# A change to a kernel

A Trainium2 kernel in raw Bass. Each change is traced through the code before it is run; then its result is given, and at the end why.

## The inputs

From the reference program:

~~~python
D_MODEL = 1024
BATCH = 1
SEQ = 256
DEPTH = 2
GRID_W = 64
CTX_LEN = 256
N_MIXERS = 3
D_FF = 4 * D_MODEL
DEEPNORM_ALPHA = (2 * DEPTH) ** 0.25
DEEPNORM_BETA = (8 * DEPTH) ** -0.25
LN_EPS = 1e-5
RMS_EPS = 1e-6
GLA_HEADS = 4
GLA_DK = D_MODEL // 2
GLA_DV = D_MODEL
GLA_HK = GLA_DK // GLA_HEADS
GLA_HV = GLA_DV // GLA_HEADS
GLA_RANK = 16
GLA_GATE_NORM = 16.0
GLA_CHUNK = 64
GLA_IN = 2 * GLA_DK + 2 * GLA_DV + 2 * GLA_RANK
SSD_DI = 2 * D_MODEL
SSD_HEADDIM = 64
SSD_HEADS = SSD_DI // SSD_HEADDIM
SSD_GROUPS = 8
SSD_REP = SSD_HEADS // SSD_GROUPS
SSD_STATE = 128
SSD_CONV = 5
SSD_CHUNK = 64
SSD_GN = SSD_GROUPS * SSD_STATE
SSD_CONV_DIM = SSD_DI + 2 * SSD_GN
SSD_IN = SSD_DI + SSD_CONV_DIM + 2 * SSD_HEADS
HY_ORDER = 2
HY_SHORT = 3
HY_EMB = 33
HY_FW = 64
HY_DECAY_TARGET = 1e-2
HY_FAST_DECAY = 0.3
HY_SLOW_DECAY = 1.5
HY_FILTER_GAIN = 0.05
HEAD_DIM = 64
N_SLOTS = D_MODEL // HEAD_DIM
CONV_CH = D_MODEL // 2
CONV_W = 3
NA_HEADS = N_SLOTS // 2
NA_ROWS = 8
def setup_inputs(seed=0):
    out = dict(first_inputs(seed))
    for name, value in second_inputs(seed + 1).items():
        if name != "x":
            out[name + "_2"] = value
    return out
def setup_inputs(seed=0):
    import zlib
    import numpy as np
    out = dict(_drawn_inputs(seed))
    spreads = {}
    factors = {'gla_b_a2': 3.145,
     'gla_norm': 6.79,
     'ssd_conv_b': 6.527,
     'ssd_d': 5.824,
     'ssd_norm': 6.71,
     'ev_q_g_2': 8.0,
     'ev_k_g_2': 8.0,
     'ev_rpb_2': 8.0,
     'od_cq_g_2': 8.0,
     'od_ck_g_2': 8.0,
     'od_sink_2': 8.0,
     'od_dq_g_2': 8.0,
     'od_dk_g_2': 8.0,
     'od_lam_q2_2': 8.0,
     'od_lam_k2_2': 8.0,
     'od_subln_g_2': 4.792}
    for name, (base, spread) in spreads.items():
        noise = np.random.default_rng([zlib.crc32(name.encode()), seed]).standard_normal(out[name].shape)
        drawn = base * np.exp(spread * noise) if base else spread * noise
        out[name] = jnp.asarray(drawn.astype(out[name].dtype))
    for name, factor in factors.items():
        out[name] = (out[name] * factor).astype(out[name].dtype)
    return out
~~~

## The kernel

This version passes the check below. Parts that the changes do not touch are left out, as marked.

~~~python
from contextlib import ExitStack
import itertools
import math
import numpy as np
import concourse.bass as bass
from concourse import mybir
F32 = mybir.dt.float32
ALU = mybir.AluOpType
ACT = mybir.ActivationFunctionType
AX = mybir.AxisListType
P = 128
EXP_LN = "natural_log_exp_and_others"
D = 1024
KD = D // P
LAT = 256
CTX = 256
TOK = LAT + CTX
ROWS, GRID = 4, 64
ALPHA = 4 ** 0.25
LN_EPS, RMS_EPS = 1e-5, 1e-6
NBANK = 6
SLOTS = 4
# ... lines 23 to 25 left out
C_ID, C_TRIF, C_TRIB, C_ONE, C_HALF, C_COL, C_FLIP, C_IOTA, C_RANK, C_CAP = 0, 128, 256, 384, 512, 640, 704, 832, 960, 968
# ... lines 27 to 66 left out
    def __init__(self, sem):
        self.sem, self.made, self.seen = sem, 0, {}
    def given(self):
        self.made += 1
        return self.sem, 1
    def taken(self, who, n=1):
        self.seen[who] = self.seen.get(who, 0) + n
        return self.sem, self.seen[who]
    def passed(self, who, n=1):
        self.seen[who] = self.seen.get(who, 0) + n
class Chain:
    def __init__(self, eng, sem):
        self.eng, self.sem, self.n = eng, sem, 0
# ... lines 80 to 83 left out
    def wait(self, n=None):
        self.eng.wait_ge(self.sem, self.n if n is None else n)
class Banks:
    def __init__(self, banks, full, free):
        self.banks, self.full_sem, self.free_sem, self.base = banks, full, free, 0
        self.count = len(free)
    def __getitem__(self, i):
        return self.banks[(self.base + i) % self.count]
    def empty(self, pe, i):
        g = self.base + i
        if g >= self.count:
            pe.wait_ge(self.free_sem[g % self.count], g // self.count)
        return self.banks[g % self.count]
    def full(self, eng, i):
        eng.wait_ge(self.full_sem, self.base + i + 1)
        return self.banks[(self.base + i) % self.count]
    def freed(self, eng, i):
        g = self.base + i
        eng.wait_ge(self.free_sem[g % self.count], g // self.count + 1)
    def release(self, eng, i):
        eng.drain().then_inc(*self.free(i))
    def free(self, i):
        return self.free_sem[(self.base + i) % self.count], 1
class Weights:
    def __init__(self, slots, landed):
        self.slots, self.landed, self.plan, self.done = slots, landed, [], []
        self.dmas = [0] * SLOTS
    def block(self, pe, pieces, kt):
        n = len(self.plan)
        self.plan.append((pieces, kt))
        self.dmas[n % SLOTS] += len(pieces)
        pe.wait_ge(self.landed[n % SLOTS], 16 * self.dmas[n % SLOTS])
        return self.view(n)
# ... lines 117 to 122 left out
        count = sum(len(self.plan[m][0]) for m in range(n % SLOTS, n + 1, SLOTS))
# ... lines 124 to 126 left out
        pieces, kt = self.plan[n]
        cols = sum(p.shape[-1] for p in pieces)
        return self.slots[n % SLOTS][:, 0:kt * cols].rearrange("p (k c) -> p k c", k=kt)
    def used(self, sem, count):
        self.done.append((sem, count))
class Ring:
    def __init__(self, landed):
        self.landed, self.dmas = landed, [0] * len(landed)
        self.plan, self.done, self.vacant, self.second_pass = [], [], {}, None
    def lay(self, parts):
        self.parts, self.at = parts, (0, 0)
# ... lines 138 to 141 left out
        self.at = part, off + size
        return self.parts[part][0], self.parts[part][1][:, off:off + size], off, off + size
    def block(self, pe, pieces, kt):
        n = len(self.plan)
        at = self.place(kt * sum(p.shape[-1] for p in pieces))
        self.plan.append((pieces, kt, at))
        self.dmas[n % len(self.landed)] += len(pieces)
        pe.wait_ge(self.landed[n % len(self.landed)], 16 * self.dmas[n % len(self.landed)])
        return self.view(n)
    def view(self, n):
        return self.plan[n][2][1].rearrange("p (k c) -> p k c", k=self.plan[n][1])
    def used(self, sem, count):
        self.done.append((sem, count))
# ... lines 155 to 165 left out
def build(nc, I, out, stop=None):
    ctx = ExitStack()
    with ctx:
        def sb(name, shape):
            return ctx.enter_context(nc.sbuf_tensor(name, shape, F32))
        def sem(name):
            return ctx.enter_context(nc.semaphore(name))
        const = sb("const", [P, C_KEPT])
        hT = sb("hT", [P, KD, TOK])
        uT = sb("uT", [P, KD, TOK])
        slot_store = sb("slot", [P, SLOTS * SLOT])
# ... lines 177 to 181 left out
        rstds = [rstd_pair[:, i, :] for i in range(2)]
        eps_cols = sb("eps", [P, 2])
        eps_col = {LN_EPS / ALPHA ** 2: eps_cols[:, 0:1], RMS_EPS: eps_cols[:, 1:2]}
# ... lines 185 to 190 left out
        one = const[:, C_ONE:C_ONE + P]
        half = const[:, C_HALF:C_HALF + P]
        full_sem = sem("products")
        free_sem = [sem(f"bank_free{i}") for i in range(NBANK)]
        W = Weights(slots, [sem(f"weights_landed{i}") for i in range(SLOTS)])
        signals = {}
        BLOCKS = 11
        R = Ring([sem(f"rows_landed{i}") for i in range(BLOCKS)])
        def S(name):
            if name not in signals:
                signals[name] = Signal(sem(name))
            return signals[name]
# ... lines 203 to 236 left out
        def vc(name, i=0):
            return VT[:, col[name] + i:col[name] + i + 1]
# ... lines 239 to 258 left out
            def pe(self, pe, B):
                pass
            def act(self, act, B, ch):
                pass
            def dve(self, dve, B, ch):
                pass
            def pool(self, pool, B, ch):
                pass
        def dve_link(ch, ins):
            n = ch(ins)
            ch.wait(n)
# ... lines 270 to 467 left out
        late_guest = (rooms(arena_at(16384, D), arena_at(17408, D)), condition_rows(arena_at(18432, 2 * D), both_sides))
        early_guest = (rooms(arena_at(12288, D), arena_at(13312, D)),
                       condition_rows(arena_at(14336, 2 * D), [(0, 0), (0, 1)]))
        hidden_guest = (rooms(arena_at(19456, D), arena_at(20480, D)),
# ... lines 472 to 477 left out
        class AdaGuest:
            written = None
            def __init__(self, quarters, places, room=late_guest, skip=0, stop=None, done=()):
# ... lines 481 to 517 left out
            def begin(self, act):
                for blk, s in self.needed():
                    act.dma_start(self.rows[blk, s], conditions[2 * blk + s].rearrange("(a c) -> a c", a=2).partition_broadcast(P))\
                       .then_inc(rows_landed, 16)
                for n in range(min(ROOMS, self.total)):
                    self.load(act, n)
            def loads(self, act, place):
# ... lines 525 to 532 left out
            def sums(self, dve, ch, place):
                for n, s in self.sum_at.get(place, ()):
                    blk, layer, f, sides = self.items[n]
# ... lines 536 to 560 left out
        def snaked(ap, rev):
            g = ap.rearrange("p (r two c) -> p r two c", two=2, c=GRID)
            return g[:, :, 0, :], (g[:, :, 1, ::-1] if rev else g[:, :, 1, :])
        def modulate_lat(act, k, src, scale, bias, snake):
            kw = dict(scale=scale[:, k, 0:1], bias=bias[:, k, 0:1])
# ... lines 566 to 571 left out
        def modulate_ctx(dve, k, src, scale, bias):
            dve.tensor_scalar(uT[:, k, LAT:TOK], src[:, k, LAT:TOK], scale[:, k, 1:2], bias[:, k, 1:2], ALU.mult,
                              ALU.add).then_inc(*S("u_ctx").given())
# ... lines 575 to 595 left out
        class Norm:
            def __init__(self, ln, m, q, T, snake, rms=False):
                self.ln, self.m, self.q, self.T, self.snake, self.rms = ln, m, q, T, snake, rms
                self.sides = 2 if T == TOK and not rms else 1
                self.products = 1 if ln is None else 2 + rms
                self.at, self.acc, self.sq = KD, n_acc, rl
            def tile(self, eng, B, k):
                B.freed(eng, k)
            def scale_bias(self):
                if self.ln is None or self.rms:
                    return shift_scale(self.m, self.q)
                return fold[:, 0, :, :], fold[:, 1, :, :]
            def dve_begin(self, dve, ch):
# ... lines 609 to 620 left out
            def act_tile(self, act, B, k):
# ... lines 622 to 625 left out
                dst = self.acc[1] if k == 0 else self.sq[k % 2]
                act.activation(dst[:, 0:T], hT[:, k, 0:T], ACT.Square).then_inc(*S("nsq").given())
            def dve_tile(self, dve, B, ch, k):
# ... lines 629 to 642 left out
                    dve.wait_ge(S("sq_used").sem, S("sq_used").made)
            def pe(self, pe, B):
# ... lines 645 to 647 left out
                if self.ln is not None:
                    total = B.empty(pe, i)
                    pe.matmul(total[:, 0:T], one, self.acc[0][:, 0:T], start=True, stop=False)
                    i += 1
                squares = B.empty(pe, i)
# ... lines 653 to 669 left out
            def root(self, act, ch, src, T, **kw):
                ch.wait(ch(act.activation(rstds[0][:, 0:T], src, ACT.Ln, **kw)))
                act.activation(rstds[0][:, 0:T], rstds[0][:, 0:T], ACT.Exp, scale=-0.5).then_inc(*S("root").given())
            def dve_end(self, dve, B, ch):
# ... lines 674 to 679 left out
                mean, var = self.acc[0][:, 0:T], self.acc[1][:, 0:T]
# ... lines 681 to 695 left out
                    dve.tensor_tensor(hT[:, k, 0:T], hT[:, k, 0:T], r[:, 0:T], ALU.mult).then_inc(*S("normed").given())
# ... lines 697 to 699 left out
                        dve.wait_ge(S("normed").sem, S("normed").made)
# ... lines 701 to 705 left out
            def dve_rms(self, dve, ch, T):
                for k in range(KD):
                    dve.tensor_tensor(uT[:, k, 0:T], hT[:, k, 0:T], rstds[0][:, 0:T], ALU.mult)\
                       .then_inc(*S("normed").given())
                    if T == TOK:
                        dve.wait_ge(S("normed").sem, S("normed").made)
# ... lines 712 to 721 left out
            def act_end(self, act, B, ch):
# ... lines 723 to 732 left out
                if not self.rms:
                    self.act_modulate(act, hT)
                    act.wait_ge(S("u_lat").sem, S("u_lat").made)
                    for k in range(KD):
                        if self.sides == 2:
                            act.wait_ge(*S("u_ctx").taken("act"))
                        self.affine(act, k)
                    return
                for k in range(KD):
                    act.wait_ge(*S("normed").taken("act"))
                    ch.wait(ch(self.affine(act, k)))
                    act.activation(n_lat[:, k, :], hT[:, k, 0:LAT], ACT.Square).then_inc(*S("lat_squares").given())
# ... lines 745 to 747 left out
                S("u_ctx").passed("act", KD)
            def affine(self, act, k):
                v = hT[:, k, 0:self.T]
                return act.activation(v, v, ACT.Identity, scale=vc("ln_g", self.ln + k), bias=vc("ln_b", self.ln + k))
            def act_modulate(self, act, src):
# ... lines 753 to 758 stand in the diff
                if ready:
                    ready(pe, k)
                ins = pe.matmul(bank[0:m, 0:t1 - t0], w[:, k, c0:c0 + m], x[:, k, t0:t1], start=(k == 0),
                                stop=(k == kt - 1))
                if k == kt - 1:
                    ins.then_inc(full_sem, 1)
        def first_features(pe, B, tiles, T):
# ... lines 766 to 768 left out
            for k in range(KD):
                pe.wait_ge(*S("u_lat").taken("pe"))
                if both:
                    pe.wait_ge(*S("u_ctx").taken("pe"))
# ... lines 773 to 782 left out
        class Residual(Stage):
            products = KD
            def __init__(self, w, x, kt, m, q, T, snake, norm=None, gated=False, ready=None, begun=None, guest=None):
                self.norm, self.gated, self.begun, self.guest = norm, gated, begun, guest
                self.ready = ready or (lambda pe, k: pe.wait_ge(*S("gated").taken("pe")))
# ... lines 788 to 792 left out
            def pe(self, pe, B):
                if self.begun:
                    self.begun.finish(pe, B)
                for c in range(self.per if self.begun else 0, KD, self.per):
                    w = W.block(pe, [self.w[:, c * P:(c + self.per) * P]], self.kt)
                    for j in range(self.per):
                        ready = self.ready if self.joined and c == j == 0 else None
                        feature_major(pe, B, c + j, w, j * P, self.x, self.kt, 0, self.T, ready=ready)
                    W.used(full_sem, B.base + c + self.per)
# ... lines 802 to 805 left out
                    act.wait_ge(S("gla_y").sem, 8)
# ... lines 807 to 816 left out
            def dve(self, dve, B, ch):
# ... lines 818 to 820 left out
                if self.gated:
                    dve.wait_ge(*S("root").taken("dve"))
                for k in range(KD):
# ... lines 824 to 826 left out
                    def add(h, y, s):
                        return dve.scalar_tensor_tensor(out=h, in0=y, scalar=self.m[:, 8 * self.q + k, s:s + 1], in1=h,
                                                        op0=ALU.mult, op1=ALU.add)
# ... lines 830 to 845 left out
                    if self.norm:
                        self.norm.dve_tile(dve, B, ch, k)
                    if self.guest:
                        self.guest.sums(dve, ch, k)
                if self.norm:
# ... lines 851 to 862 stand in the diff
            def both(self, bank):
                return self.part(bank).unsqueeze(2).broadcast_to([P, self.u, 2, self.n])
        class RowTiles(Tiles):
            def __init__(self, v):
                u, n = v.shape[1] // 2, v.shape[2] // 2
                self.u, self.n = u, n
                self.c11, self.c12 = v[:, 0:u, 0:n], v[:, u:2 * u, 0:n]
                self.c21, self.c22 = v[:, 0:u, n:2 * n], v[:, u:2 * u, n:2 * n]
                self.second = v[:, :, n:2 * n].rearrange("p (s u) t -> p u s t", s=2)
# ... lines 872 to 886 stand in the diff
            @staticmethod
            def order(units):
                first = [(q, name) for q in (0, 1) for name in ("11", "12")]
                return first + [(q, name) for q in range(units) for name in Seven.ORDER if (q, name) not in first]
            def token_sum(self, dve, step):
                made = S("token_sums")
                if step > 1:
                    dve.wait_ge(made.sem, made.made)
                out, a, b = {1: (self.t1, self.x12, self.x11), 2: (self.t2, self.x22, self.t1),
                             4: (self.t4, self.t2, self.x21), 3: (self.t3, self.t2, self.x11)}[step]
                dve.tensor_tensor(out, a, b, ALU.subtract).then_inc(*made.given())
# ... lines 898 to 901 left out
            def product(self, pe, bank, w, name, fresh, streamed=None, rows=False):
                if name in ("S1", "S2", "S4", "S3"):
                    pe.wait_ge(*S("weight_sums").taken("pe"))
                if fresh and name in self.TOKENS:
                    pe.wait_ge(*S("token_sums").taken("pe", self.TOKENS[name]))
# ... lines 907 to 919 left out
            def pool(pool, B, w, at):
                made = S("weight_sums")
                a11, a12, a21, a22 = Seven.blocks(w)
                c = a11.shape[2] // 2
                def halves_of(out, x, y, op):
                    pool.tensor_tensor(out[:, :, 0:c], x[:, :, 0:c], y[:, :, 0:c], op)
                    pool.tensor_tensor(out[:, :, c:2 * c], x[:, :, c:2 * c], y[:, :, c:2 * c], op)\
                        .then_inc(*made.given())
                halves_of(a21, a21, a22, ALU.add)
                B.full(pool, at("11"))
                pool.wait_ge(made.sem, made.made)
                halves_of(a11, a21, a11, ALU.subtract)
                B.full(pool, at("12"))
                pool.wait_ge(made.sem, made.made)
# ... lines 934 to 937 left out
            def act(act, B, c, i):
                bank = B.full(act, i)
                act.activation(c.c21, c.part(bank), ACT.Copy).then_inc(*B.free(i))
            @staticmethod
            def dve(dve, B, c, at, name):
# ... lines 943 to 960 left out
                else:
                    B.freed(dve, at("S4"))
                    ins = dve.tensor_tensor(c.second, c.second, c.both(bank), ALU.add)
                ins.then_inc(*B.free(i))
        hidden_stages = []
# ... lines 966 to 980 stand in the diff
                return S("hid_done").sem, self.quads_before + -(-tiles // 4)
            def pe_units(self, pe, B, columns):
# ... lines 983 to 1003 stand in the diff
                for step in (1, 2, 4, 3):
# ... lines 1005 to 1011 stand in the diff
            def tiles(self, q):
                return self.hid[:, 4 * q:4 * q + 4, :]
            def pe(self, pe, B):
                self.pe_units(pe, B, lambda q: self.w1[:, 512 * q:512 * q + 512])
                if self.ctx:
                    pe.wait_ge(S("bias_loads").sem, 16)
                    for k in range(KD):
                        bank = B.empty(pe, 56 + k)
                        for t in range(2):
# ... lines 1021 to 1045 stand in the diff
                    for k in range(KD):
                        bank = B.full(dve, 56 + k)
                        dve.tensor_copy(hT[:, k, LAT:TOK], bank[:, 0:CTX]).then_inc(*B.free(56 + k))
# ... lines 1049 to 1056 stand in the diff
                self.lay(T, nf, 2 * len(self.quad), nf * T + 4 * T)
                self.other = arena_at(nf * T, 4, T)
                self.products = len(self.order)
            def tiles(self, q):
                c, m = self.quad[q // 2]
                return self.other[:, 0:m, :] if q % 2 else self.hid[:, c:c + m, :]
            def pe(self, pe, B):
                def columns(q):
                    c, m = self.quad[q // 2]
# ... lines 1066 to 1089 stand in the diff
                        dve.wait_ge(*S("silu").taken("dve"))
                        B.freed(dve, i)
                        h = self.tiles(q - 1)
                        dve.tensor_tensor(h, h, self.tiles(q), ALU.mult).then_inc(*S("hid_done").given())
        down_stages = []
        class Down(Stage):
            joined = True
            pooled = True
            NU = KD // 2
            def __init__(self, w, src, m, q, norm, guest=None):
# ... lines 1100 to 1114 left out
            def tile_done(self, eng, B, k):
                eng.wait_ge(S("tiles_done").sem, 2 * (self.before + self.NU) + k + 1)
            def at(self, c, u):
                return lambda name: self.index[c, u, name]
            def pe(self, pe, B):
                for i, (c, u, name) in enumerate(self.order):
                    a, b = self.chunks[c]
                    if name == "11":
                        if u == 0:
                            pe.wait_ge(*self.src.made(b))
# ... lines 1125 to 1127 left out
                    if name == "S3":
                        W.used(full_sem, B.base + i + 1)
# ... lines 1130 to 1151 left out
            def add(self, dve, j, f, s, cols):
                return dve.scalar_tensor_tensor(out=hT[:, f, cols], in0=self.out[:, j, cols],
                                                scalar=self.m[:, 8 * self.q + f, s:s + 1], in1=hT[:, f, cols], op0=ALU.mult,
                                                op1=ALU.add)
# ... lines 1156 to 1218 left out
        class GlaProject(Stage):
# ... lines 1220 to 1228 left out
            products = len(order)
            joined = True
            pooled = True
            def __init__(self, guest):
                self.guest = guest
                self.blocks = []
                self.out = {"k": Tiles(g_k), "v0": RowTiles(g_v[:, :, 0:512]), "v1": RowTiles(g_v[:, :, 512:1024]),
                            "g0": Tiles(g_g[:, 0:4, :]), "g1": Tiles(g_g[:, 4:8, :])}
            def at(self, u):
                return lambda name: self.index[u, name]
# ... lines 1239 to 1284 left out
                        act.wait_ge(S("loads").sem, 16 * len(stages[0].later_loads()))
# ... lines 1286 to 1348 left out
        class GlaScan(Stage):
            joined = True
# ... lines 1351 to 1353 left out
            def __init__(self):
# ... lines 1355 to 1505 left out
                    act.wait_ge(S("gla_y").sem, 2 * self.gates.index(s) - 2)
# ... lines 1507 to 1527 left out
                    dve.tensor_tensor(o, o, rb, ALU.mult).then_inc(*S("gla_y").given())
# ... lines 1529 to 1601 left out
            def __init__(self, w, x, kt, n):
                self.w, self.x, self.kt, self.n, self.k = w, x, kt, n, 0
            def tile(self, j):
                return ada_rows_bank[:, j * LAT:j * LAT + LAT]
# ... lines 1606 to 1692 left out
            def tile(self, g, j):
                return [2 * g, 2 * g + 1, 16 + g, 24 + g][j]
# ... lines 1695 to 1852 left out
                        act.wait_ge(S("squares").sem, S("squares").made)
# ... lines 1854 to 1964 left out
                        dve.tensor_tensor(y, y, s_z[:, 2 * k:2 * k + 2, :], ALU.mult).then_inc(*S("normed").given())
        m_y = arena_at(0, KD, TOK)
# ... lines 1967 to 1990 left out
        class EvenProject(Stage):
            joined = True
            pooled = True
            FLIPS = [(raw, first, heads, c) for raw, first, heads in m_braw for c in range(0, heads * 384, 512)]
# ... lines 1995 to 2016 left out
            def at(self, u):
                return lambda name: self.index[u, name]
# ... lines 2019 to 2091 left out
                dve.wait_ge(S("u_lat").sem, self.u_ready[0])
                dve.wait_ge(S("u_ctx").sem, self.u_ready[1])
# ... lines 2094 to 2244 left out
                        n = ch(dve.tensor_tensor_reduce(out=s, in0=s, in1=it["bias"][a], scale=1.0, scalar=m, op0=ALU.add,
                                                        op1=ALU.max, accum_out=m))
# ... lines 2247 to 2356 left out
            def at(self, u):
                return lambda name: self.index[u, name]
# ... lines 2359 to 2478 left out
        NE = 8
# ... lines 2480 to 2488 left out
        class Router(Stage):
# ... lines 2490 to 2513 left out
                R.vacant["uT"] = [(full_sem, B.base + self.TURN[3] + 1)]
# ... lines 2515 to 2538 left out
            def dve(self, dve, B, ch):
# ... lines 2540 to 2566 left out
                count, number = routing[:, 6, :], const[:, C_IOTA:C_IOTA + NE]
# ... lines 2568 to 2604 left out
        class ExpertRows:
            def __init__(self, name, at, first, last):
                self.name, self.at, self.first, self.last = name, at, first, last
                self.shape = (P, I[name].shape[3])
# ... lines 2609 to 2613 left out
        class Experts(Stage):
            all_banks = True
            def __init__(self, n):
# ... lines 2617 to 2657 left out
            def hidden_pe(self, pe, B, e):
                used = S("expert_rows")
# ... lines 2660 to 2679 left out
            def output_pe(self, pe, B, e):
                used = S("expert_rows")
# ... lines 2682 to 2811 left out
        class Store(Stage):
            products = 4
# ... lines 2814 to 2821 left out
            def dve(self, dve, B, ch):
                for i in range(4):
                    bank = B.full(dve, i)
                    dve.tensor_copy(self.orow[:, i // 2, 512 * (i % 2):512 * (i % 2) + 512], bank[:, :]).then_inc(*B.free(i))
            def act(self, act, B, ch):
                for t in range(2):
                    for c in range(2):
                        B.freed(act, 2 * t + c)
                    act.dma_start(out[0, t * P:t * P + P, :], self.orow[:, t, :]).then_inc(S("stored").sem, 16)
                act.wait_ge(S("stored").sem, 32)
        M = mods
        y8 = g_o
        dense = [i for i, step in enumerate(GlaProject.order) if step[0] not in ("logit", "rows")]
        early = [dense[6 + (29 * n) // 23] for n in range(24)]
        def six(blk, layer, both):
            return [(blk, layer, q, 1 + (q in both)) for q in range(6)]
        def spread(first, last, n):
            return [first + (last - first) * i // max(n - 1, 1) for i in range(n)]
        ada01, ada10, ada11 = six(0, 1, (0, 1)), six(1, 0, range(6)), six(1, 1, (0, 1))
        even = [i for i, (kind, _) in enumerate(EvenProject.listed()) if kind not in ("sum", "flip")]
        even_places = [even[17 + 13 * n // 11] for n in range(12)]
        early_work = AdaGuest(six(0, 0, range(6))[2:5], early, early_guest)
# ... lines 2844 to 2853 stand in the diff
        begun = Begun(I["ssd_w_out"][0], s_y, 16, 2)
        stages += [Ssd(begun), Residual(I["ssd_w_out"][0], s_y, 16, M[1], 2, LAT, True, norm=Norm(16, M[1], 3, LAT, False),
                                        gated=True, begun=begun)]
        mark["b1l1m"] = len(stages)
        hid = HiddenRelu2(I["ffn_w1"][1], LAT, ctx=True)
# ... lines 2859 to 2868 stand in the diff
        stages += [OddProject(), Attention(*odd_attention()),
                   Residual(I["od_w_out_2"][0], m_y, KD, M[3], 2, LAT, False, norm=Norm(None, M[3], 3, LAT, False))]
        mark["b2l1m"] = len(stages)
        stages += [Router()]
        loop_at = len(stages) + 1
        stages += [Experts(n) for n in range(2)]
        if stop is not None:
            stages, loop_at = stages[:mark[stop]], None
# ... lines 2877 to 2880 left out
        block = ctx.enter_context(nc.Block())
# ... lines 2882 to 2888 left out
        def run(name, eng, ch):
            B, own = Banks(banks_t, full_sem, free_sem), Banks(banks_t, expert_full, expert_free)
            barriers = [0]
            def stage(n, st):
                if n and not st.joined:
                    eng.drain().then_inc(stage_done[name], 1)
                    barriers[0] += 1
                    for other in ENG:
                        if other != name:
                            eng.wait_ge(stage_done[other], barriers[0])
# ... lines 2899 to 2908 left out
            eng.drain().then_inc(experts_done[name], 1)
# ... lines 2910 to 2934 left out
        def _(sync):
# ... lines 2936 to 2950 left out
            def stream_experts(blocks):
                sync.wait_ge(S("ranked").sem, 1)
                chosen = {}
                for n in blocks:
                    pieces, kt, _ = R.plan[n]
# ... lines 2956 to 2995 left out
~~~

## The check

Each version is built for the chip and then run in the instruction-level simulator with its race detector on. The run must end, and the outputs must be finite and agree with the reference within bounds. A version can fail by a data race, a semaphore race, a deadlock, NaN or inf, wrong values, a read of memory that it has not written, or a refusal by the build. The simulator fills memory that was never written with NaN and refuses most reads of bytes that still belong to an earlier tile.

## Change 1, to the kernel above

~~~diff
--- before.py
+++ after.py
@@ -753,6 +753,103 @@
                 for k in range(KD):
                     act.wait_ge(*S("normed").taken("act"))
                     modulate_lat(act, k, src, *self.scale_bias(), self.snake)
+        class HalfNorm(Norm):
+            def __init__(self, ln, m, q, side):
+                super().__init__(ln, m, q, TOK, False)
+                self.side, self.cols = side, (slice(0, LAT), slice(LAT, TOK))[side]
+                self.products = 1 if ln is None else 2
+            def act_tile(self, act, B, k):
+                self.tile(act, B, k)
+                if 3 <= k:
+                    act.wait_ge(*S("sq_used").taken("act"))
+                dst = self.acc[1] if k == 0 else self.sq[k % 2]
+                act.activation(dst[:, self.cols], hT[:, k, self.cols], ACT.Square).then_inc(*S("nsq").given())
+                if k == KD - 1:
+                    S("sq_used").passed("act")
+            def dve_tile(self, dve, B, ch, k):
+                c = self.cols
+                if k == 0:
+                    dve.wait_ge(*S("nsq").taken("dve"))
+                if k == KD - 1:
+                    S("nsq").passed("dve")
+                    return
+                if k and self.ln is not None:
+                    self.tile(dve, B, k)
+                    a = hT[:, 0, c] if k == 1 else self.acc[0][:, c]
+                    dve_link(ch, dve.tensor_tensor(self.acc[0][:, c], a, hT[:, k, c], ALU.add))
+                if k:
+                    dve.wait_ge(*S("nsq").taken("dve"))
+                    ins = dve.tensor_tensor(self.acc[1][:, c], self.acc[1][:, c], self.sq[k % 2][:, c], ALU.add)
+                    ins.then_inc(*S("sq_used").given())
+                    dve.wait_ge(S("sq_used").sem, S("sq_used").made)
+            def pe(self, pe, B):
+                c, n, i = self.cols, LAT, self.at
+                pe.wait_ge(*S("sq_used").taken("pe", KD - 2))
+                if self.ln is not None:
+                    total = B.empty(pe, i)
+                    pe.matmul(total[:, 0:n], one, self.acc[0][:, c], start=True, stop=False)
+                    i += 1
+                squares = B.empty(pe, i)
+                pe.matmul(squares[:, 0:n], one, self.acc[1][:, c], start=True, stop=False)
+                if self.ln is not None:
+                    self.tile(pe, B, KD - 1)
+                    pe.matmul(total[:, 0:n], one, hT[:, KD - 1, c], start=False, stop=True).then_inc(full_sem, 1)
+                pe.wait_ge(*S("nsq").taken("pe", KD))
+                pe.matmul(squares[:, 0:n], one, self.sq[(KD - 1) % 2][:, c], start=False, stop=True).then_inc(full_sem, 1)
+            def dve_sums(self, dve, B, ch):
+                if self.ln is None:
+                    return
+                c, n = self.cols, LAT
+                mean, var = self.acc[0][:, c], self.acc[1][:, c]
+                bank = B.full(dve, self.at)
+                dve_link(ch, dve.tensor_scalar(mean, bank[:, 0:n], -1.0 / D, None, ALU.mult))
+                B.release(dve, self.at)
+                bank = B.full(dve, self.at + 1)
+                dve_link(ch, dve.tensor_tensor(var, mean, mean, ALU.mult))
+                dve.scalar_tensor_tensor(out=var, in0=bank[:, 0:n], scalar=1.0 / D, in1=var, op0=ALU.mult,
+                                         op1=ALU.subtract).then_inc(*B.free(self.at + 1))
+            def act_root(self, act, B, ch):
+                c = self.cols
+                r = rstds[0][:, c]
+                if self.ln is None:
+                    bank = B.full(act, self.at)
+                    src, kw = bank[:, 0:LAT], dict(scale=1.0 / D, bias=eps_col[RMS_EPS])
+                else:
+                    B.freed(act, self.at + 1)
+                    src, kw = self.acc[1][:, c], dict(bias=eps_col[LN_EPS / ALPHA ** 2])
+                ch.wait(ch(act.activation(r, src, ACT.Ln, **kw)))
+                act.activation(r, r, ACT.Exp, scale=-0.5).then_inc(*S("root").given())
+            def dve_scale(self, dve, B, ch, ks):
+                c, normed = self.cols, S("normed")
+                if ks[0] == 0:
+                    dve.wait_ge(*S("root").taken("dve"))
+                    if self.ln is None:
+                        B.release(dve, self.at)
+                r, src = rstds[0][:, c], uT if self.ln is None else hT
+                if self.ln is not None:
+                    at = [ch(dve.tensor_tensor(hT[:, k, c], hT[:, k, c], self.acc[0][:, c], ALU.add)) for k in ks]
+                for j, k in enumerate(ks):
+                    if self.ln is not None:
+                        ch.wait(at[j])
+                    dve.tensor_tensor(src[:, k, c], hT[:, k, c], r, ALU.mult).then_inc(*normed.given())
+                if self.side == 1:
+                    first = normed.made - len(ks) + 1
+                    for j, k in enumerate(ks):
+                        dve.wait_ge(normed.sem, first + j)
+                        modulate_ctx(dve, k, src, *self.scale_bias())
+            def act_scale(self, act):
+                src = uT if self.ln is None else hT
+                for k in range(KD):
+                    act.wait_ge(*S("normed").taken("act"))
+                    modulate_lat(act, k, src, *self.scale_bias(), False)
+            def act_affine(self, act, ks):
+                if self.ln is None:
+                    return
+                for k in ks:
+                    if self.side == 1:
+                        act.wait_ge(*S("u_ctx").taken("act"))
+                    v = hT[:, k, self.cols]
+                    act.activation(v, v, ACT.Identity, scale=vc("ln_g", self.ln + k), bias=vc("ln_b", self.ln + k))
         def feature_major(pe, B, i, w, c0, x, kt, t0, t1, m=P, ready=None):
             bank = B.empty(pe, i)
             for k in range(kt):
@@ -851,12 +948,90 @@
                     self.norm.dve_end(dve, B, ch)
                 if self.guest:
                     self.guest.dve(dve, ch)
+        class Split(Stage):
+            def __init__(self, w, x, m, q, snake, ln, norm_m, norm_q, ready=None, guest=None):
+                self.w, self.x, self.m, self.q, self.snake, self.ready, self.guest = w, x, m, q, snake, ready, guest
+                self.joined = ready is not None
+                self.ctx, self.lat = HalfNorm(ln, norm_m, norm_q, 1), HalfNorm(ln, norm_m, norm_q, 0)
+                order = [("ctx", k) for k in range(KD)] + [("lat", 0), ("lat", 1)]
+                order += [("norm", j) for j in range(self.ctx.products)] + [("lat", k) for k in range(2, KD)]
+                self.order, self.index = order, {ev: i for i, ev in enumerate(order)}
+                self.products = len(order)
+                self.ctx.at = self.index["norm", 0]
+                self.ctx.tile = lambda eng, B, k: B.freed(eng, self.index["ctx", k])
+                self.added = None
+            def lat_tile(self, eng, B, k):
+                eng.wait_ge(self.added[k][0], self.added[k][1])
+            def pe(self, pe, B):
+                w = {}
+                self.added = [(B.free(self.index["lat", k])[0], (B.base + self.index["lat", k]) // B.count + 1) for k in range(KD)]
+                self.lat.tile = self.lat_tile
+                for i, (kind, k) in enumerate(self.order):
+                    if kind == "norm":
+                        if k == 0:
+                            self.ctx.pe(pe, B)
+                        continue
+                    if k // 4 not in w:
+                        w[k // 4] = W.block(pe, [self.w[:, k * P:k * P + 512]], KD)
+                    t0, t1 = (0, LAT) if kind == "lat" else (LAT, TOK)
+                    ready = (lambda pe, n: self.ready(pe, kind, n)) if self.ready and k == 0 else None
+                    feature_major(pe, B, i, w[k // 4], k % 4 * P, self.x, KD, t0, t1, ready=ready)
+                    if kind == "lat" and k % 4 == 3:
+                        W.used(full_sem, B.base + i + 1)
+            def act(self, act, B, ch):
+                if self.guest:
+                    act.wait_ge(S("gla_y").sem, 8)
+                    self.guest.begin(act)
+                for i, (kind, k) in enumerate(self.order):
+                    if kind == "ctx":
+                        self.ctx.act_tile(act, B, k)
+                    if kind == "norm" and k == 0:
+                        self.ctx.act_root(act, B, ch)
+                        S("normed").passed("act", KD)
+                        if self.ctx.ln is None:
+                            S("u_ctx").passed("act", KD)
+                    if kind == "lat":
+                        self.lat.act_tile(act, B, k)
+                        if k >= 4:
+                            self.ctx.act_affine(act, (2 * k - 8, 2 * k - 7))
+                    if self.guest:
+                        self.guest.loads(act, i - 1)
+            def dve(self, dve, B, ch):
+                self.ctx.sides = 2
+                self.ctx.dve_begin(dve, ch)
+                for i, (kind, k) in enumerate(self.order):
+                    if kind == "norm":
+                        if k == 0:
+                            self.ctx.dve_sums(dve, B, ch)
+                        continue
+                    bank = B.full(dve, i)
+                    def add(h, y, s):
+                        return dve.scalar_tensor_tensor(out=h, in0=y, scalar=self.m[:, 8 * self.q + k, s:s + 1], in1=h,
+                                                        op0=ALU.mult, op1=ALU.add)
+                    y = bank[:, 0:LAT]
+                    if kind == "ctx":
+                        ins = add(hT[:, k, LAT:TOK], y, 1)
+                    elif self.snake:
+                        for y, h in zip(snaked(y, True), snaked(hT[:, k, 0:LAT], False)):
+                            ins = add(h, y, 0)
+                    else:
+                        ins = add(hT[:, k, 0:LAT], y, 0)
+                    ins.then_inc(*B.free(i))
+                    (self.ctx if kind == "ctx" else self.lat).dve_tile(dve, B, ch, k)
+                    if self.guest:
+                        self.guest.sums(dve, ch, i - 1)
+                    if kind == "lat":
+                        if k == 1 and self.guest:
+                            self.guest.dve(dve, ch)
+                        if 2 <= k < 6:
+                            self.ctx.dve_scale(dve, B, ch, (2 * k - 4, 2 * k - 3))
         class Tiles:
-            def __init__(self, v):
+            def __init__(self, v, swap=False):
                 u, n = v.shape[1] // 2, v.shape[2] // 2
                 self.u, self.n = u, n
-                self.c11, self.c12 = v[:, 0:u, 0:n], v[:, 0:u, n:2 * n]
-                self.c21, self.c22 = v[:, u:2 * u, 0:n], v[:, u:2 * u, n:2 * n]
+                a, b = (slice(n, 2 * n), slice(0, n)) if swap else (slice(0, n), slice(n, 2 * n))
+                self.c11, self.c12 = v[:, 0:u, a], v[:, 0:u, b]
+                self.c21, self.c22 = v[:, u:2 * u, a], v[:, u:2 * u, b]
                 self.second = v[:, u:2 * u, :].rearrange("p u (s t) -> p u s t", s=2)
             def part(self, bank):
                 return bank[:, 0:self.u * self.n].rearrange("p (u t) -> p u t", u=self.u)
@@ -872,15 +1047,16 @@
         class Seven:
             ORDER = ("11", "12", "S1", "22", "S2", "S4", "S3")
             TOKENS = {"S1": 1, "22": 2, "S3": 1}
-            def __init__(self, x, at, room=None, store=None):
+            def __init__(self, x, at, room=None, store=None, swap=False):
                 kt, T = x.shape[1], x.shape[2]
                 h, n = kt // 2, T // 2
                 room = room or h * n
                 rooms = [arena_at(at + i * room, h, n) for i in range(3)] if store is None else \
                         [store[:, i * h * n:i * h * n + h * n].rearrange("p (h n) -> p h n", h=h) for i in range(3)]
                 self.h, self.n = h, n
-                self.x11, self.x12 = x[:, 0:h, 0:n], x[:, 0:h, n:T]
-                self.x21, self.x22 = x[:, h:kt, 0:n], x[:, h:kt, n:T]
+                a, b = (slice(n, T), slice(0, n)) if swap else (slice(0, n), slice(n, T))
+                self.x11, self.x12 = x[:, 0:h, a], x[:, 0:h, b]
+                self.x21, self.x22 = x[:, h:kt, a], x[:, h:kt, b]
                 self.t1, (self.t2, self.t3, self.t4) = self.x12, rooms
                 self.right = {"11": self.x11, "12": self.x21, "S1": self.t1, "22": self.t4, "S2": self.t2, "S4": self.x22,
                               "S3": self.t3}
@@ -966,15 +1142,38 @@
         class Hidden(Stage):
             joined = True
             pooled = True
+            lead = None
             def lay(self, T, tiles, units, at):
                 self.T, self.hid = T, arena_at(0, tiles, T)
-                self.seven = Seven(uT[:, :, 0:T], at)
+                self.seven = Seven(uT[:, :, 0:T], at, swap=self.lead is not None)
                 self.order = Seven.order(units)
+                if self.lead:
+                    self.order[1:1] = [("lead", j) for j in range(self.lead.products)]
+                    self.lead.at = 1
                 self.index = {ev: i for i, ev in enumerate(self.order)}
                 self.units, self.blocks = units, []
                 self.quads_before = hidden_stages[-1].quads_before + hidden_stages[-1].quads if hidden_stages else 0
                 self.quads = -(-tiles // 4)
                 hidden_stages.append(self)
+            def cells(self, q):
+                return Tiles(self.tiles(q), self.lead is not None)
+            def lead_act(self, act, B, ch, q, name):
+                if (q, name) == ("lead", 0):
+                    self.lead.act_root(act, B, ch)
+                    self.lead.act_scale(act)
+                    if self.guest:
+                        self.guest.begin(act)
+                        self.guest.loads(act, 0)
+                if (q, name) == (1, "12"):
+                    act.wait_ge(S("u_lat").sem, S("u_lat").made)
+                    self.lead.act_affine(act, range(KD))
+            def guest_loads(self, act, i):
+                if i or not self.lead:
+                    self.guest.loads(act, i)
+            def lead_dve(self, dve, B, ch):
+                self.lead.dve_sums(dve, B, ch)
+                for k in range(0, KD, 2):
+                    self.lead.dve_scale(dve, B, ch, (k, k + 1))
             def at(self, q):
                 return lambda name: self.index[q, name]
             def made(self, tiles):
@@ -983,21 +1182,30 @@
                 views = {}
                 for i, (q, name) in enumerate(self.order):
                     streamed = None
+                    if q == "lead":
+                        if name == 0:
+                            self.lead.pe(pe, B)
+                        continue
                     if name == "11":
                         self.blocks.append(len(W.plan))
                         views[q] = W.block(pe, [columns(q)], KD)
                     if q == 0 and name in ("11", "12"):
-                        streamed = lambda: pe.wait_ge(*S("u_lat").taken("pe"))
+                        streamed = lambda: pe.wait_ge(*S("u_ctx" if self.lead else "u_lat").taken("pe"))
                     self.seven.product(pe, B.empty(pe, i), views[q], name, q == 0, streamed)
                     if name == "S3":
                         W.used(full_sem, B.base + i + 1)
                     if (q, name) == (0, "12"):
-                        S("u_ctx").passed("pe", KD if self.T == TOK else 0)
+                        if self.lead:
+                            S("u_lat").passed("pe", KD)
+                        else:
+                            S("u_ctx").passed("pe", KD if self.T == TOK else 0)
                         self.u_ready = S("u_lat").seen["pe"], S("u_ctx").seen["pe"]
             def pool(self, pool, B, ch):
                 for q, n in enumerate(self.blocks):
                     Seven.pool(pool, B, W.arrived(pool, n), self.at(q))
-            def token_sums(self, dve, B):
+            def token_sums(self, dve, B, ch):
+                if self.lead:
+                    self.lead_dve(dve, B, ch)
                 dve.wait_ge(S("u_lat").sem, self.u_ready[0])
                 if self.T == TOK:
                     dve.wait_ge(S("u_ctx").sem, self.u_ready[1])
@@ -1005,7 +1213,8 @@
                     self.seven.token_sum(dve, step)
         class HiddenRelu2(Hidden):
             ctx_row = arena_at(21504, 2, D)
-            def __init__(self, w1, T, guest=None, ctx=False):
+            def __init__(self, w1, T, guest=None, ctx=False, lead=None):
+                self.lead = lead
                 self.guest, self.ctx, self.w1 = guest, ctx, w1
                 self.lay(T, 32, 8, 32 * T)
                 self.products = 56 + (KD if ctx else 0)
@@ -1021,25 +1230,29 @@
                             ins = pe.transpose(bank[:, t * P:t * P + P], self.ctx_row[:, t, k * P:k * P + P], ident)
                         ins.then_inc(full_sem, 1)
             def act(self, act, B, ch):
-                if self.guest:
+                if self.guest and not self.lead:
                     self.guest.begin(act)
                 if self.ctx:
                     act.dma_start(self.ctx_row, I["ctx_2"].rearrange("o (t p) d -> p (o t) d", p=P))\
                        .then_inc(S("bias_loads").sem, 16)
                 for i, (q, name) in enumerate(self.order):
+                    if self.lead:
+                        self.lead_act(act, B, ch, q, name)
                     if name == "11":
-                        Seven.act(act, B, Tiles(self.tiles(q)), i)
+                        Seven.act(act, B, self.cells(q), i)
                     if self.guest:
-                        self.guest.loads(act, i)
+                        self.guest_loads(act, i)
                     if name == "S3":
                         B.freed(act, i)
                         h = self.tiles(q)
                         ch.wait(ch(act.activation(h, h, ACT.Relu)))
                         act.activation(h, h, ACT.Square).then_inc(*S("hid_done").given())
             def dve(self, dve, B, ch):
-                self.token_sums(dve, B)
+                self.token_sums(dve, B, ch)
                 for i, (q, name) in enumerate(self.order):
-                    Seven.dve(dve, B, Tiles(self.tiles(q)), self.at(q), name)
+                    if q == "lead":
+                        continue
+                    Seven.dve(dve, B, self.cells(q), self.at(q), name)
                     if self.guest:
                         self.guest.sums(dve, ch, i)
                 if self.ctx:
@@ -1049,8 +1262,8 @@
                     S("ctx_in").given()
                     dve.drain().then_inc(S("ctx_in").sem, 1)
         class HiddenSwiglu(Hidden):
-            def __init__(self, w1, w3, T, guest=None):
-                self.guest = guest
+            def __init__(self, w1, w3, T, guest=None, lead=None):
+                self.guest, self.lead = guest, lead
                 nf = w1.shape[1] // P
                 self.w = (w1, w3)
                 self.quad = [(c, min(4, nf - c)) for c in range(0, nf, 4)]
@@ -1066,24 +1279,28 @@
                     return self.w[q % 2][:, c * P:(c + m) * P]
                 self.pe_units(pe, B, columns)
             def act(self, act, B, ch):
-                if self.guest:
+                if self.guest and not self.lead:
                     self.guest.begin(act)
                 for i, (q, name) in enumerate(self.order):
                     if name == "11":
                         if q % 2 and q > 1:
                             act.wait_ge(S("hid_done").sem, self.quads_before + q // 2)
-                        Seven.act(act, B, Tiles(self.tiles(q)), i)
+                        Seven.act(act, B, self.cells(q), i)
+                    if self.lead:
+                        self.lead_act(act, B, ch, q, name)
                     if self.guest:
-                        self.guest.loads(act, i)
+                        self.guest_loads(act, i)
                     if name == "S3" and q % 2 == 0:
                         B.freed(act, i)
                         h = self.tiles(q)
                         act.activation(h, h, ACT.Silu).then_inc(*S("silu").given())
                 act.preload_act_table_set(EXP_LN)
             def dve(self, dve, B, ch):
-                self.token_sums(dve, B)
+                self.token_sums(dve, B, ch)
                 for i, (q, name) in enumerate(self.order):
-                    Seven.dve(dve, B, Tiles(self.tiles(q)), self.at(q), name)
+                    if q == "lead":
+                        continue
+                    Seven.dve(dve, B, self.cells(q), self.at(q), name)
                     if self.guest:
                         self.guest.sums(dve, ch, i)
                     if name == "S3" and q % 2:
@@ -2844,10 +3061,10 @@
         out_work = AdaGuest(ada10[2:3], range(6), out_guest, stop=6)
         stages = [Start()]
         stages += [GlaProject(early_work), GlaScan(),
-                   Residual(I["gla_w_out"][0], y8, KD, M[0], 2, TOK, True, norm=Norm(0, M[0], 3, TOK, False),
-                            ready=lambda pe, k: k % 4 == 0 and pe.wait_ge(S("gla_y").sem, 7 + k // 4),
-                            guest=out_work)]
-        hid = HiddenRelu2(I["ffn_w1"][0], TOK, AdaGuest(six(0, 0, range(6))[5:6] + ada01[0:4], spread(5, 52, 40), hidden_guest))
+                   Split(I["gla_w_out"][0], y8, M[0], 2, True, 0, M[0], 3, guest=out_work,
+                         ready=lambda pe, kind, k: k % 4 == 0 and pe.wait_ge(S("gla_y").sem, (7 if kind == "lat" else 3) + k // 4))]
+        hid = HiddenRelu2(I["ffn_w1"][0], TOK, AdaGuest(six(0, 0, range(6))[5:6] + ada01[0:4], spread(7, 54, 40), hidden_guest),
+                          lead=stages[-1].lat)
         stages += [hid, Down(I["ffn_w2"][0], hid, M[0], 5, Norm(8, M[1], 0, TOK, True),
                              AdaGuest(ada01[4:6] + ada10[0:4], spread(4, 50, 38), down_guest, stop=44, done=out_work.items))]
         mark = {"b1l0": len(stages)}
@@ -2859,10 +3076,10 @@
         stages += [hid, Down(I["ffn_w2"][1], hid, M[1], 5, Norm(24, M[2], 0, LAT, False, True))]
         mark["b1"] = len(stages)
         stages += [EvenProject(AdaGuest(ada10[3:5], even_places, even_guest, skip=4)), Attention(*even_attention()),
-                   Residual(I["ev_w_out_2"][0], m_y, KD, M[2], 2, TOK, False, norm=Norm(None, M[2], 3, TOK, False))]
+                   Split(I["ev_w_out_2"][0], m_y, M[2], 2, False, None, M[2], 3)]
         mark["b2l0m"] = len(stages)
         hid = HiddenSwiglu(I["ffn_w1_2"][0], I["ffn_w3_2"][0], TOK,
-                           AdaGuest(ada10[5:6] + ada11[0:5], spread(5, 78, 48), late_guest))
+                           AdaGuest(ada10[5:6] + ada11[0:5], spread(6, 79, 48), late_guest), lead=stages[-1].lat)
         stages += [hid, Down(I["ffn_w2_2"][0], hid, M[2], 5, Norm(None, M[3], 0, TOK, False),
                              AdaGuest(ada11[5:6], spread(5, 48, 8), down_guest))]
         mark["b2l0"] = len(stages)
~~~

### Trace

1. The diff, hunk by hunk.
 - `HalfNorm` is added. It normalises one 256-column side using `n_acc`, `rl`, `rstds[0]` and signals `nsq`, `sq_used`, `root`, `normed`, `u_ctx`, with 2 PSUM products (1 if `ln is None`).
 - `Split` is added. It issues eight context tiles, two latent tiles, the context norm, then six latent tiles.
 - `Tiles` and `Seven` take `swap`, which exchanges the two token halves.
 - `Hidden` takes `lead`, inserts `("lead", j)` products into `order`, and swaps its streamed signal from `u_lat` to `u_ctx`.
 - `HiddenRelu2` and `HiddenSwiglu` accept `lead` and route act and dve work through it.
 - The stage list replaces two `Residual` stages by `Split` and passes `.lat` as `lead`. Guest places move from `spread(5, 52, 40)` to `spread(7, 54, 40)` and from `spread(5, 78, 48)` to `spread(6, 79, 48)`.

2. Do the `HalfNorm` counts balance? In `dve_tile`, k=0 takes one `nsq`, k=1..6 take six, and k=7 passes one, giving 8. The `sq_used` gives are k=1..6, six in all. PE takes `KD - 2` = 6. Act takes five at k=3..7 and passes one, giving 6. At k=3 act overwrites `sq[1]`, last read at k=1, and `sq_used` has reached 1. At k=7 it overwrites `sq[1]` again, and the fifth increment closes k=5. Balanced.

3. Can the latent half disturb the context half's unfinished sum? Latent tiles 0 and 1 precede `("norm", 0)`, and act then writes `acc[1][:, 0:256]`. PE reads `self.acc[1][:, c]` with c = 256:512. The columns are disjoint. The `sq_used` and `nsq` thresholds PE waits for are reached by context increments, which come earlier in dve and act order.

4. `Split` bank indices for ln=0: context 0..7, latent 8 and 9, norm 10 and 11, latent 12..17, and `self.products = len(order)` = 18. `ctx.at` is 10. `ctx.pe` issues `total` with its increment at 11 and `squares` at 12, matching `B.full(dve, self.at)` and `self.at + 1`. `total` is released by the drain and `squares` by `then_inc(*B.free(self.at + 1))`, one free each. `self.added` stores the same semaphore and value that `Banks.freed` computes, captured while the old base holds, so the later stage may use it.

5. Does the context scaling stall? Dve runs `dve_scale` at latent k=2..5 for pairs (0,1)..(6,7). Act runs `act_affine` at k=4..7 for the same pairs, two tiles later, each with `u_ctx` taken. In `dve_scale`, `ch.wait(at[j])` separates add from multiply, and `dve.wait_ge(normed.sem, first + j)` separates multiply from modulation. The Trainium skill says same-engine read-after-write on VectorE needs a semaphore, and each link here has one.

6. Readiness uses `(7 if kind == "lat" else 3) + k // 4`, so context waits for `gla_y` 3 and 4. The gate order that makes the context sequences first lies in omitted lines; it is not decided here. The lambda's late-bound `kind` is called inside the same trip, so it is current.

7. Swap: `x11` and `x21` become context columns 256:512, and `x12`, `x22` latent. Products "11" and "12" read `x11` and `x21`, both context, so streaming on `u_ctx` fits. The result cells are swapped likewise in `Tiles`, and `second` adds the same bank to both halves, so it is symmetric. In-place `t1` overwrites the latent `x12` after `u_lat` is complete, and `S4` reads `x22`, which is untouched.

8. Lead within `Hidden`: `self.order[1:1]` places lead 0 and 1 after (0,"11"). `self.lead.at = 1`. Act frees product 0 through `Seven.act`, then does the root. Dve computes `dve_sums` from 1 and 2, then takes `root`. PE proceeds with (0,"12") on `u_ctx`. No cycle appears.

9. How many products does the first hidden stage issue? `Seven.order(8)` has 8 × 7 = 56 entries. The lead has ln=0, so `self.products = 1 if ln is None else 2` gives 2, and `order` has 58 entries. `pe_units` loops over `enumerate(self.order)`, uses `B.empty(pe, i)` for i up to 57, and the lead's pair also increments `full_sem`. So 58 increments and 58 bank uses.

10. What does the stage declare? `HiddenRelu2.__init__` calls `self.lay(T, 32, 8, 32 * T)` and then keeps `self.products = 56 + (KD if ctx else 0)`. With `ctx=False` this is 56. `HiddenSwiglu` has `self.products = len(self.order)`, which includes its lead, so only the first hidden stage is short, by 2. The statement that advances `base` is omitted; `Banks.base` starts at 0, every index is stage-relative, and the stages declare `products`, which is the printed quantity available for that advance.

11. Consequence in the following `Down`. Let b be hidden's base. Down's base becomes b+56 while hidden's last two products are b+56 and b+57. Down's product 0 takes bank (b+56) % 6, the very bank holding (7,"S4"). `empty` waits for `g // 6` frees, which only covers the use before (7,"S4"), so dve's read of it is not ordered against PE's new write by this wait. Likewise product 1 meets (7,"S3").

12. The other direction: a reader of Down's product 0 waits `full_sem >= b + 57`. Hidden's 57th increment, from (7,"S4"), already meets it; Down's first product is increment b+59. So act's `Seven.act` copy may read the bank while PE still writes it. Could `src.made` close this? It holds PE back, not the reader, so the full wait still opens early. This shift persists for every Down product: each reader is let through two products ahead.

13. Does it hang instead? Full counts run ahead of the waits and extra frees arrive, so waits are met too early rather than never. The bank free semaphores also receive increments that later waits misattribute, a secondary effect.

14. Remaining places: guest place 0 is loaded explicitly at lead 0, and `guest_loads` skips i=0, so it is loaded once. Sums skip lead trips 1 and 2, while the spread begins at 7 or 6. The RMS `Split` declares 17 and releases its bank in `dve_scale` at latent k=2, before bank reuse at product 16.

15. Weighing: the norm arithmetic, swap and second split hold on the printed lines. The undercount in `HiddenRelu2` removes the order between TensorE writes and the readers of the same PSUM bank throughout the first `Down`. The Trainium skill treats two engines on one bank and quadrant as a collision needing a semaphore. Wrong values and misattributed free counts would come behind it. The forecast is a data race on PSUM banks, met at the start of the first `Down`.

Verdict before the run: it fails with a data race (chance of passing: 6 in 100).

### Result

The version failed with a data race.

~~~text
RaceCondition: Single-core race (core 0)
WRITE(slot) without proper synchronization with prior op READ(slot) which is PE instruction #1339, but this WRITE is only synchronized with PE instructions through #1330.
Prior Instruction I-1749 :  PE Matmult wait:S[bank_free2]>=30 out=[dt.float32@bank2_set:[[512, 128], [1, 256]]] in=[dt.float32@arena_set:[[23936, 128], [1, 256]], dt.float32@slot_set+8192:[[16384, 128], [1, 128]]] start_tensor_calc=True stop_tensor_calc=False tile_size=(128, 128) tile_position=(0, 0) 
Current Instruction I-23797 :  PL TensorTensor wait:S[weight_sums]>=53 out=[dt.float32@slot_set+8192:[[16384, 128], [256, 8], [1, 64]]] in=[dt.float32@slot_set+8320:[[16384, 128], [256, 8], [1, 64]], dt.float32@slot_set+8192:[[16384, 128], [256, 8], [1, 64]]] op=AluOpType.subtract 
~~~

## Trying a fix

Steps 10 to 12 found it: `HiddenRelu2` declares 56 products and issues 58. `bank_free2` at 30 means index 182, base + 56 of the hidden stage. The Pool's full wait for `Down`'s first "11" therefore stops at (7,"S4"), PE #1330; the eight matmuls of "S3" follow, and #1339 still reads `slot_set+8192`.

~~~diff
--- before.py
+++ after.py
@@ -1218,5 +1218,5 @@
                 self.guest, self.ctx, self.w1 = guest, ctx, w1
                 self.lay(T, 32, 8, 32 * T)
-                self.products = 56 + (KD if ctx else 0)
+                self.products = len(self.order) + (KD if ctx else 0)
             def tiles(self, q):
                 return self.hid[:, 4 * q:4 * q + 4, :]
@@ -1226,5 +1226,5 @@
                     pe.wait_ge(S("bias_loads").sem, 16)
                     for k in range(KD):
-                        bank = B.empty(pe, 56 + k)
+                        bank = B.empty(pe, len(self.order) + k)
                         for t in range(2):
                             ins = pe.transpose(bank[:, t * P:t * P + P], self.ctx_row[:, t, k * P:k * P + P], ident)
@@ -1258,6 +1258,6 @@
                 if self.ctx:
                     for k in range(KD):
-                        bank = B.full(dve, 56 + k)
-                        dve.tensor_copy(hT[:, k, LAT:TOK], bank[:, 0:CTX]).then_inc(*B.free(56 + k))
+                        bank = B.full(dve, len(self.order) + k)
+                        dve.tensor_copy(hT[:, k, LAT:TOK], bank[:, 0:CTX]).then_inc(*B.free(len(self.order) + k))
                     S("ctx_in").given()
                     dve.drain().then_inc(S("ctx_in").sem, 1)
~~~

The first hidden stage now declares 58, so `Down` starts at the index after (7,"S3") and its full and free counts name its own products. The context transposes keep index 56, since that stage has no lead; their literals merely follow the order's length. The risk is a second fault hidden behind this one, in the left-out `gla_y` gate order or guest rooms, or in the RMS split. The printed counts balance, which favours a pass. Chance of passing: 82 in 100.

The patched version passed the check.

The run confirms that declaring 58 products removes the race; the patched version was not run on a chip. The patch cures the fault and gives up nothing of the change. The index edits for the context transposes change no value, since that stage has no lead, and were not needed or tested alone. That 182 is the hidden base + 56, and that #1330 ends "S4" with eight matmuls of "S3" after it, rest on left-out lines; both are likely. On that count #1339 is not part of "S3" but the first matmul of `Down`'s own "11": its moving operand starts at offset 0 of `arena_set`, where `self.hid` lies, and it reads the weight block that the Pool subtract overwrites. It took index 182 because the short count gave `Down` the base that (7,"S4") had already used.

## Why change 1 failed

The rule comes from the code: `Banks.full` waits for `self.base + i + 1` on `full_sem`, so it names the right product only if `self.base + i`, with `base` advanced by the declared counts, is the number of products issued before it. Before the change no lead existed and 56 was the true count. A chip would likely be harmed (not run): the Trainium skill's architecture page says engines run in parallel and unsynchronized access is a real hazard, and weights would change under a matmul.

The trace in hindsight. Steps 9, 10 and 12 decided it, and they hold. The site differed: the trace named PSUM readers such as `Seven.act`, while the message names the weight slot, whose Pool writer passes through the same `B.full`. The PSUM races of steps 11 and 12 follow from the same count; no run shows them, and the patched version does not have that count. Steps 10 and 11 inferred the base advance, whose line is left out; the pass supports it, as the patch changes no other value. Step 6 rested on left-out gate order; the patched version keeps that line and passes.

To carry over. When entries are inserted into a stage's product list, compare its declared product count with the number of products it issues, those outside the list included, in every subclass: a short count that no other stage makes up lets later full-waits on the same semaphore be met by an earlier product, exposing weight slots as well as PSUM banks.
